# A change to a kernel

A Trainium2 kernel in raw Bass. Each change is traced through the code before it is run; then its result is given, and at the end why.

## The inputs

From the reference program:

~~~python
D_MODEL = 1024
BATCH = 1
SEQ = 256
DEPTH = 1
CTX_LEN = 256
GRID_W = 64
EPS = 1e-6
HG_HEADS = 4
HG_DK = 128
HG_DV = 128
HG_KDIM = HG_HEADS * HG_DK
HG_WIDTH = HG_HEADS * HG_DV
CHUNK = 32
HY_WIDTH = 512
HY_SHORT = 3
HY_EMB = 33
HY_FILTER_HIDDEN = 64
HY_FILTER_SCALE = 0.05
HY_DECAY_TARGET = 1e-2
HY_FAST_PCT = 0.3
HY_SLOW_PCT = 1.5
SPLIT_POINTS = (HG_KDIM, 2 * HG_KDIM, 3 * HG_KDIM, 3 * HG_KDIM + HG_WIDTH,
                3 * HG_KDIM + 2 * HG_WIDTH, 3 * HG_KDIM + 2 * HG_WIDTH + 3 * HY_WIDTH)
IN_WIDTH = 3 * HG_KDIM + 2 * HG_WIDTH + 3 * HY_WIDTH + 2 * D_MODEL
N_GROUPS = 4
EXPERTS_PER_GROUP = 8
TOP_K = 2
D_EXPERT = 512
F32 = jnp.float32
DEPTH_2 = 2
N_EVEN = (DEPTH_2 + 1) // 2
N_ODD = DEPTH_2 // 2
M_HEADS = 4
M_HEAD_DIM = D_MODEL // M_HEADS
M_WIDTH = M_HEADS * M_HEAD_DIM
M_CHUNK = 128
M_CONV = 3
P_WINDOWS = (2, 4, 8, 16)
P_GROUPS = len(P_WINDOWS)
P_GROUP_DIM = D_MODEL // P_GROUPS
P_WIDTH = P_GROUPS * P_GROUP_DIM
N_GATE = 4 * M_HEADS
def setup_inputs(seed=0):
    out = dict(first_inputs(seed))
    for name, value in second_inputs(seed + 1).items():
        if name != "x":
            out[name + "_2"] = value
    return out
def setup_inputs(seed=0):
    import zlib
    import numpy as np
    out = dict(_drawn_inputs(seed))
    spreads = {}
    factors = {'ctx': 7.865,
     'c_ctx': 8.0,
     'ada_b': 2.954,
     'norm1_g': 3.154,
     'hgrn_lb': 4.976,
     'hgrn_norm_g': 6.464,
     'hy_conv_b': 8.0,
     'hy_filt_b1': 3.851,
     'hy_filt_freq1': 5.291,
     'hy_filt_freq2': 6.272,
     'moe_router_g_b': 8.0,
     'moe_router_e_b': 4.723,
     'b_mod_2': 2.702,
     'g_pre_2': 3.625,
     'g_post_2': 6.809,
     'ab_mnorm_2': 8.0,
     'ab_pool_scale_2': 8.0,
     'c_sink_2': 64.0}
    for name, (base, spread) in spreads.items():
        noise = np.random.default_rng([zlib.crc32(name.encode()), seed]).standard_normal(out[name].shape)
        drawn = base * np.exp(spread * noise) if base else spread * noise
        out[name] = __import__('jax').numpy.asarray(drawn.astype(out[name].dtype))
    for name, factor in factors.items():
        out[name] = (out[name] * factor).astype(out[name].dtype)
    return out
~~~

## The kernel

This version passes the check below. Parts that the changes do not touch are left out, as marked.

~~~python
import functools
from contextlib import ExitStack
import numpy as np
import concourse.bass as bass
from concourse import mybir
F32 = mybir.dt.float32
I32 = mybir.dt.int32
ALU = mybir.AluOpType
ACT = mybir.ActivationFunctionType
AXX = mybir.AxisListType.X
P = 128
D = 1024
DT = D // P
T = 256
TT = T // P
T2 = 2 * T
# ... lines 17 to 21 left out
NG, NE, FE = 4, 8, 512
NX = NG * NE
# ... lines 24 to 26 left out
MH, MD = 4, 256
# ... lines 28 to 113 left out
def layout(inputs):
# ... lines 115 to 121 left out
    for n, at in enumerate((0, 64, 32, 96)):
# ... lines 123 to 145 left out
    a["c_w_in_2"] = np.concatenate([w[:, order], w[:, D:D + 512], w[:, D + 512:][:, order]], 1)
# ... lines 147 to 161 left out
        self.tensor, self.words, self.at = tensor, words, 0
# ... lines 163 to 165 left out
        self.at = mark
# ... lines 167 to 177 left out
def bc(ap, shape):
    return ap.broadcast_to(shape)
def build(nc, d, out):
    ctx = ExitStack()
    with ctx:
        def sb(name, shape, dt=F32):
            return ctx.enter_context(nc.sbuf_tensor(name, shape, dt))
        def sem(name):
            return ctx.enter_context(nc.semaphore(name))
        ident = sb("ident", [P, P])
        ones = sb("ones", [P, P])
        epsc = sb("epsc", [P, 1])
# ... lines 190 to 192 left out
        mod1 = sb("mod1", [P, 48, 2])
        mod2 = sb("mod2", [P, 48, 2])
        coef = sb("coef", [P, 2, DT])
        gcoef = sb("gcoef", [P, 2, DT])
        X = sb("X", [P, DT, T2])
        H = sb("H", [P, DT, T2])
        rstd = sb("rstd", [P, 2, P])
# ... lines 200 to 211 left out
        bank = [ctx.enter_context(nc.psum_tensor(f"bank{i}", [P, 512], F32)) for i in range(8)]
        def vec(name, a=0, b=None):
            at, w = COL[name]
            return vecs[:, at + a:at + (w if b is None else b)]
# ... lines 216 to 221 left out
        sq_ready, sumsq_done, std_done, rinv_done, rstd_mm = sem("sq_ready"), sem("sumsq_done"), sem("std_done"), sem("rinv_done"), sem("rstd_mm")
        scaled, hmod = sem("scaled"), sem("hmod")
        small_in = sem("small_in")
        out_done = sem("out_done")
        class Chain:
            def __init__(self, eng, s):
                self.eng, self.s, self.n = eng, s, 0
            def link(self, ins):
                self.n += 1
                ins.then_inc(self.s, 1)
# ... lines 232 to 296 left out
        def chunk_wait(pe, c):
            _, s, turns, _ = chunks[c]
            pe.wait_ge(slot_filled[s], 16 * turns)
        def slot_k(c, k, a, b):
            return slot_ap(chunks[c][1])[:, k * 512 + a:k * 512 + b]
        def slot_w(c, k, a, b):
            return slot_ap(chunks[c][1])[:, k * 1024 + a:k * 1024 + b]
        def load_chunk(sp, c):
            src, s, _, displaced = chunks[c]
            if displaced is not None:
# ... lines 307 to 319 stand in the diff
                if k == DT - 1:
                    mm.then_inc(sumsq_done, 1)
        def norm_spread_pe(pe, n):
            u = norm_use["pe"]
            norm_use["pe"] += 1
            q = n // 4
            pe.wait_ge(rinv_done, u + 1)
            for j in range(4):
                mm = nc.tensor.matmul(bank[NORM_BANK[u]][:, j * q:(j + 1) * q], bc(ident[:, 32 * j:32 * j + 1], [P, P]), rstd[:, u % 2, 0:q],
                                      start=True, stop=True, skip_group_check=True)
            mm.then_inc(rstd_mm, 1)
        def norm_pe(pe, src, n):
            norm_sum_pe(pe, src, n, range(DT))
            norm_spread_pe(pe, n)
        def squares_act(act, src, sq, s):
            for k in range(DT):
                nc.scalar.activation(sq[:, k, s], src[:, k, s], ACT.Square).then_inc(sq_ready, 1)
        def std_act(act, n):
            u = norm_use["act"]
            norm_use["act"] += 1
            act.wait_ge(sumsq_done, STD_BEFORE[u])
            nc.scalar.activation(rstd[:, u % 2, 0:n // 4], bank[NORM_BANK[u]][:, 0:n // 4], ACT.Sqrt, bias=epsc[:], scale=1.0 / D).then_inc(std_done, 1)
        def norm_inv_dve(dve, n):
            u = norm_use["dve"]
            dve.wait_ge(std_done, STD_BEFORE[u])
            nc.vector.reciprocal(rstd[:, u % 2, 0:n // 4], rstd[:, u % 2, 0:n // 4]).then_inc(rinv_done, 1)
        def norm_rows_dve(dve):
            u = norm_use["dve"]
            norm_use["dve"] += 1
            dve.wait_ge(rstd_mm, STD_BEFORE[u])
            return bank[NORM_BANK[u]]
        mod_use = {"act": 0, "dve": 0}
        def coef_dve(chain, g, mod, at_scale, halves):
            for j in halves:
                chain.link(nc.vector.tensor_scalar(coef[:, j, :], mod[:, at_scale:at_scale + DT, j], 1.0, None, ALU.add))
                chain.link(nc.vector.tensor_tensor(coef[:, j, :], coef[:, j, :], g, ALU.mult))
        def modulate_dve(dve, halves):
            rows = norm_rows_dve(dve)
            for k in range(DT):
                for j in halves:
                    s = slice(j * T, (j + 1) * T)
                    at = slice(0, T) if len(halves) == 1 else s
                    mod_use["dve"] += 1
                    nc.vector.scalar_tensor_tensor(out=H[:, k, s], in0=X[:, k, s], scalar=coef[:, j, k:k + 1],
                                                   in1=rows[:, at], op0=ALU.mult, op1=ALU.mult).then_inc(scaled, 1)
        def modulate_act(act, mod, at_shift, halves):
            for k in range(DT):
                for j in halves:
                    s = slice(j * T, (j + 1) * T)
                    mod_use["act"] += 1
                    act.wait_ge(scaled, mod_use["act"])
                    nc.scalar.activation(H[:, k, s], H[:, k, s], ACT.Identity,
                                         bias=mod[:, at_shift + k, j:j + 1]).then_inc(hmod, 1)
# ... lines 373 to 394 left out
        def loads_sync(sp, c):
            if c == 0:
                sp.dma_start(X[:, :, 0:T], d["x"]).then_inc(x_in, 16)
                sp.dma_start(pos, d["pos"]).then_inc(x_in, 16)
            elif c == 1:
                sp.dma_start(X[:, :, T:T2], d["ctx"]).then_inc(ctx_in, 16)
        def loads_act(act):
# ... lines 402 to 406 left out
            act.dma_start(ident[:], d["ident"]).then_inc(vecs_in, 16)
# ... lines 408 to 412 left out
        def mod_rows_pe(pe, m):
# ... lines 414 to 416 left out
            for k in range(DT):
                for g in range(4):
                    mm = nc.tensor.matmul(bank[5][32 * g:32 * g + 32, 0:P], csil[:, m // 12, k, :], slot_k(mod_chunk[m], k, g * P, (g + 1) * P),
                                          start=(k == 0), stop=(k == DT - 1), skip_group_check=True)
            mm.then_inc(mrow_mm, 1)
            last_use[mod_chunk[m]] = (mrow_mm, m + 1)
        def mod_cols_pe(pe, m):
# ... lines 424 to 428 left out
            nc.tensor.transpose(bank[4][:, 0:P], modrow[:, m % 2, :], ident[:]).then_inc(mcol_mm, 1)
        def mod_step_dve(dve, m):
# ... lines 431 to 435 left out
            mod, b, at = (mod1, "ada_b", 4 * m) if m < 12 else (mod2, "bm2", 4 * (m - 12))
            nc.vector.tensor_tensor(mod[:, at:at + 4, :], bank[4][:, 0:P].rearrange("p (g r) -> p g r", r=32)[:, :, 0:2],
                                    bc(vec(b, at, at + 4).unsqueeze(2), [P, 4, 2]), ALU.add).then_inc(mcol_out, 1)
        def mod_pe(pe):
# ... lines 440 to 465 left out
            norm_sum_pe(pe, H, T2, range(DT))
            spectra(1, 2)
            norm_spread_pe(pe, T2)
# ... lines 469 to 471 left out
        def mod_act(act, chain):
# ... lines 473 to 482 left out
            squares_act(act, X, H, slice(0, T2))
# ... lines 484 to 487 left out
            std_act(act, T2)
# ... lines 489 to 496 left out
        def mod_dve(dve, chain):
# ... lines 498 to 519 left out
            nc.vector.tensor_tensor(X[:, :, 0:T], X[:, :, 0:T], pos, ALU.add).then_inc(x_ready, 1)
# ... lines 521 to 524 left out
            nc.vector.tensor_tensor(lbt, lbv, bc(lbc.unsqueeze(1), [P, 2, 8]), ALU.subtract).then_inc(lb_e, 1)
# ... lines 526 to 564 left out
        def proj_first(pe, c, rhs, n, modulated, extra=None):
# ... lines 566 to 569 left out
            for k in range(DT):
                pe.wait_ge(hmod, modulated(k))
# ... lines 572 to 619 left out
        def in1_act(act, chain):
# ... lines 621 to 623 left out
            for dr in range(2):
                for j in range(4):
                    b = next_tile(act)[:].rearrange("p (s t) -> p s t", s=2)
                    nc.scalar.activation(sg[:, :, dr, j, :], b, ACT.Sigmoid)
                    nc.scalar.activation(sn[:, :, dr, j, :], b, ACT.Sigmoid, scale=-1.0).then_inc(proj_out, 1)
# ... lines 629 to 656 left out
        def gla_pe(pe):
# ... lines 658 to 678 left out
            for dr in range(2):
                pe.wait_ge(gq_done, 3 * dr + 2)
                for t in range(TT):
                    for h in range(H1):
                        s = slice(h * T + t * P, h * T + (t + 1) * P)
                        mm = nc.tensor.matmul(bank[n][:, h * P:(h + 1) * P], ge[:, dr, 1, s], ge[:, dr, 0, s], start=True, stop=True,
                                              skip_group_check=True)
# ... lines 686 to 707 left out
            for i in range(NCH):
# ... lines 709 to 720 left out
                for dr in range(2):
                    cidx = i if dr == 0 else NCH - 1 - i
                    for h in range(H1):
                        c0 = (h % 2) * T + cidx * CHUNK
                        mm = nc.tensor.matmul(bank[6 + h // 2][:, c0:c0 + CHUNK], st_all[:, i % 2, dr, h, :],
                                              cum[:, 0, dr, h, cidx * CHUNK:(cidx + 1) * CHUNK], start=False, stop=(i == NCH - 1),
                                              skip_group_check=True)
                mm.then_inc(inter_mm, 1)
            for b in range(2):
                pe.wait_ge(osq_done, b + 1)
                nc.tensor.matmul(bank[4 + b][:], ones[:], dif[:, 0, b * 512:(b + 1) * 512], start=True, stop=True).then_inc(osum_mm, 1)
# ... lines 732 to 734 left out
        def gla_act(act, chain):
            act.dma_start(X[:, :, T:T2], d["ctx_2"]).then_inc(ctx2_in, 16)
            act.dma_start(gmask_f, d["gla_mask"].bitcast(F32)).then_inc(mask_in, 16)
            for dr in range(2):
                for h in range(H1):
                    n = dr * H1 + h
                    nc.scalar.activation(sg[:, :, dr, h, :], sg[:, :, dr, h, :], ACT.Ln, bias=lbc[:, n:n + 1],
                                         scale=omlb[:, n:n + 1]).then_inc(logf_done, 1)
            def raw(n):
                b = next_tile(act)
                nc.scalar.copy(H[:, n, T:T2], b[:, 0:T]).then_inc(proj_out, 1)
# ... lines 746 to 759 left out
            for dr in range(2):
                ins = nc.scalar.copy(st_all[:, 0, dr, :, :].rearrange("p h v -> p (h v)"), bank[4 + dr][:])
            ins.then_inc(st_ready, 1)
            for dr in range(2):
                act.wait_ge(dif_done, 3 + 2 * dr)
                nc.scalar.activation(ge[:, dr, 0, :], dif[:, dr, :], ACT.Exp)
                nc.scalar.activation(ge[:, dr, 1, :], dif[:, dr, :], ACT.Exp, scale=-1.0).then_inc(exp_done, 1)
# ... lines 767 to 776 left out
            for b in range(2):
                nc.scalar.activation(dif[:, 0, b * 512:(b + 1) * 512], bank[6 + b][:], ACT.Square).then_inc(osq_done, 1)
            for b in range(2):
                act.wait_ge(osum_mm, b + 1)
                nc.scalar.activation(dif[:, 1, b * 512:(b + 1) * 512], bank[4 + b][:], ACT.Sqrt, bias=epsc[:], scale=1.0 / DK).then_inc(ostd_done, 1)
        def gla_dve(dve, chain):
# ... lines 783 to 786 left out
            for dr in range(2):
                for h in range(H1):
                    n = dr * H1 + h
                    ins = nc.vector.tensor_scalar(sn[:, :, dr, h, :], sn[:, :, dr, h, :], omlb[:, n:n + 1], None, ALU.mult)
# ... lines 791 to 836 left out
            for i in range(NCH - 1):
                for dr in range(2):
# ... lines 839 to 843 left out
                    for h in range(H1):
                        ins = nc.vector.scalar_tensor_tensor(out=st_all[:, (i + 1) % 2, dr, h, :], in0=st_all[:, i % 2, dr, h, :],
                                                             scalar=etot[:, dr, h * NCH + cidx:h * NCH + cidx + 1],
                                                             in1=bank[2 * (i % 2) + dr][:, h * P:(h + 1) * P], op0=ALU.mult, op1=ALU.add)
                    ins.then_inc(st_ready, 1)
# ... lines 849 to 867 left out
        def hy_pe(pe):
# ... lines 869 to 887 left out
            for j in range(4):
                for m in range(4):
                    mm = nc.tensor.matmul(bank[4 + j][:, 0:T], ys[:, m, j * P:(j + 1) * P], idft[:, m, :],
                                          start=(m == 0), stop=(m == 3), skip_group_check=True)
                mm.then_inc(y_mm, 1)
        def hy_act(act, chain):
# ... lines 894 to 897 left out
            for n in range(8):
                nc.scalar.copy(hyp[:, n, 1:T + 1], H[:, n, T:T2]).then_inc(hy_raw, 1)
# ... lines 900 to 907 left out
        def hy_dve(dve, chain):
            nc.vector.memset(hyp, 0.0).then_inc(conv_done, 1)
            for n in range(12):
# ... lines 911 to 915 left out
                chain.link(nc.vector.tensor_scalar(u, hyp[:, n, 0:T], vec("cw", n, n + 1), vec("cb", n, n + 1), ALU.mult, ALU.add))
                chain.link(nc.vector.scalar_tensor_tensor(out=u, in0=hyp[:, n, 1:T + 1], scalar=vec("cw", 12 + n, 13 + n), in1=u, op0=ALU.mult, op1=ALU.add))
                chain.link(nc.vector.scalar_tensor_tensor(out=u, in0=hyp[:, n, 2:T + 2], scalar=vec("cw", 24 + n, 25 + n), in1=u, op0=ALU.mult, op1=ALU.add))
# ... lines 919 to 930 left out
            for j in range(4):
                dve.wait_ge(y_mm, j + 1)
                y = bank[4 + j][:, 0:T]
                chain.link(nc.vector.scalar_tensor_tensor(out=ybT[:, j, :], in0=hyu[:, j, :], scalar=vec("hyd", j, j + 1), in1=y, op0=ALU.mult, op1=ALU.add))
# ... lines 935 to 944 left out
        def merge_pe(pe):
            for c in (10, 11):
# ... lines 947 to 949 left out
                if c == 10:
                    norm_sum_pe(pe, H, T, range(DT), T)
# ... lines 952 to 956 left out
            for j in range(DT):
                if j >= 2:
                    pe.wait_ge(mix_done, j - 1)
                for half, (c, y) in enumerate(((ca, yaT), (cb, ybT))):
                    for k in range(4):
                        mm = nc.tensor.matmul(bank[4 + j % 2][:, half * T:(half + 1) * T], slot_w(c, k, j * P, (j + 1) * P), y[:, k, :],
                                              start=(k == 0), stop=(k == 3), skip_group_check=True)
# ... lines 964 to 978 left out
            norm_pe(pe, H, T)
        def merge_act(act, chain):
            act.dma_start(m_mask, d["m_mask"]).then_inc(mmask_in, 16)
            act.wait_ge(ctx2_in, 16)
            squares_act(act, X, H, slice(T, T2))
# ... lines 984 to 986 left out
            modulate_act(act, mod2, 0, (1,))
            for k in range(DT):
                act.wait_ge(x1_done, k + 1)
                nc.scalar.activation(H[:, k, 0:T], X[:, k, 0:T], ACT.Square).then_inc(sq_ready, 1)
            std_act(act, T)
        def merge_dve(dve, chain):
            coef_dve(chain, vec("gpre", 0, 8), mod2, 8, (1,))
# ... lines 994 to 997 left out
            for j in range(DT):
# ... lines 999 to 1001 left out
                chain.link(nc.vector.tensor_tensor(mtmp[:, 1, :], ga[:, 1, j, :], b[:, T:T2], ALU.mult))
                ins = nc.vector.tensor_tensor(mix[:, j, :], mtmp[:, 0, :], mtmp[:, 1, :], ALU.add)
                ins.then_inc(mix_done, 1)
                dve.wait_ge(mix_done, j + 1)
            for j in range(DT):
                dve.wait_ge(wo_mm, j + 1)
                nc.vector.scalar_tensor_tensor(out=X[:, j, 0:T], in0=bank[6 + j % 2][:, 0:T], scalar=mod1[:, 16 + j, 0:1],
                                               in1=X[:, j, 0:T], op0=ALU.mult, op1=ALU.add).then_inc(x1_done, 1)
# ... lines 1010 to 1048 left out
        def weave(a, b, na, nb):
            live = [(a, na), (b, nb)]
            while live:
                for g, n in tuple(live):
                    for _ in range(n):
                        if next(g, "end") == "end":
                            live.remove((g, n))
                            break
                        yield
        def norm_sum_turn(pe, s):
# ... lines 1059 to 1065 stand in the diff
            mm.then_inc(a_mm, 1)
        def norm_spread_turn(pe):
            u = norm_use["pe"]
            norm_use["pe"] += 1
            pe.wait_ge(rinv_done, u + 1)
            b = d_turn(pe)
            for j in range(4):
                mm = nc.tensor.matmul(b[:, j * 64:(j + 1) * 64], bc(ident[:, 32 * j:32 * j + 1], [P, P]), rstd[:, u % 2, 0:64], start=True, stop=True, skip_group_check=True)
            mm.then_inc(d_mm, 1)
        def norm_std_turn(act):
            u = norm_use["act"]
            norm_use["act"] += 1
            b = a_take(act)
            nc.scalar.activation(rstd[:, u % 2, 0:64], b[:, 0:64], ACT.Sqrt, bias=epsc[:], scale=1.0 / D).then_inc(a_out, 1)
        def norm_inv_turn(dve):
            u = norm_use["dve"]
            norm_use["dve"] += 1
            dve.wait_ge(a_out, a_seen())
            nc.vector.reciprocal(rstd[:, u % 2, 0:64], rstd[:, u % 2, 0:64]).then_inc(rinv_done, 1)
# ... lines 1085 to 1091 left out
        Q, K, V, O, Z, PU, PG, OUT = (0, 1), (2, 3), (4, 5), (6, 7), (8, 9), (10, 11), (12, 13), (14, 15, 16, 17)
# ... lines 1093 to 1098 left out
        class Mixer:
            def __init__(self, hf, wide):
                self.hf, self.s, self.j = hf, (slice(T, T2) if hf == 0 else slice(0, T)), 1 - hf
                self.ym = ar.take(DT, T) if wide else H[:, :, 0:T]
# ... lines 1103 to 1136 left out
                self.G = slice(2, 4) if hf == 0 else slice(0, 2)
# ... lines 1138 to 1158 left out
        def f_src(i):
# ... lines 1160 to 1164 left out
            words = slice((i - F_AT[n]) * SLOT // 2, (i - F_AT[n] + 1) * SLOT // 2)
# ... lines 1166 to 1182 left out
        def gates_pe(pe, m):
            b = a_turn(pe)
            for k in range(DT):
                pe.wait_ge(hmod, (2 + 3 * m.hf) * DT + k + 1)
                mm = nc.tensor.matmul(b[:, 0:T], gate_w[:, k, :], H[:, k, m.s], start=(k == 0), stop=(k == DT - 1))
            mm.then_inc(a_mm, 1)
        def tiles_pe(pe, m, n, split=True):
            w_wait(pe, m, n)
            for pair in range(2):
                b = a_turn(pe)
                for j in range(2):
                    at = (2 * pair + j) * P
                    for k in range(DT):
                        mm = nc.tensor.matmul(b[:, j * T:(j + 1) * T], w_k(m, n, k, at, at + P), H[:, k, m.s], start=(k == 0), stop=(k == DT - 1), skip_group_check=True)
# ... lines 1197 to 1202 left out
        def rows_pe(pe, m, n):
            w_wait(pe, m, n)
            for t in range(TT):
                b = a_turn(pe)
                at = m.s.start + t * P
                for k in range(DT):
                    mm = nc.tensor.matmul(b[:], H[:, k, at:at + P], w_k(m, n, k, 0, 512), start=(k == 0), stop=(k == DT - 1))
# ... lines 1210 to 1215 left out
        def gate_cols_pe(pe, m):
            pe.wait_ge(w_exp, m.hf + 1)
            b = d_turn(pe)
            for q, src in enumerate((m.gt[3], m.gt[5], m.gt[6], m.gt[7])):
                for c in range(TT):
                    mm = nc.tensor.transpose(b[:, (2 * q + c) * 64:(2 * q + c + 1) * 64], src[0:64, c * P:(c + 1) * P], ident[0:64, 0:64])
            mm.then_inc(d_mm, 1)
            b = d_turn(pe)
            for dr in range(2):
                for h in range(MH):
                    r = 32 * dr + h
                    mm = nc.tensor.matmul(b[:, (dr * MH + h) * 2:(dr * MH + h) * 2 + 2], bc(ident[0:64, r:r + 1], [64, P]), mdec[0:64, m.G],
                                          start=True, stop=True, skip_group_check=True)
            mm.then_inc(d_mm, 1)
            yield
        def mlstm_pe(pe, m, h):
# ... lines 1232 to 1234 left out
            for dr in range(2):
                r = 32 * dr + h
                mm = nc.tensor.matmul(b[:, dr * T:(dr + 1) * T], bc(ident[0:64, r:r + 1], [64, P]), m.negM[0:64, :], start=True, stop=True, skip_group_check=True)
# ... lines 1238 to 1314 left out
        def norm_steps_pe(pe, m):
            norm_sum_turn(pe, m.s)
            yield
            norm_spread_turn(pe)
            yield
# ... lines 1320 to 1345 left out
        def gate_in_act(act, m):
            b = a_take(act)
            nc.scalar.activation(m.gt[0], b[:, 0:T], ACT.Identity, bias=vec("gb")).then_inc(a_out, 1)
        def gate_exp_act(act, chain, m):
            act.wait_ge(g_neg, m.hf + 1)
            chain.link(nc.scalar.activation(m.gt[1], m.gt[1], ACT.Exp))
            nc.scalar.activation(m.gt[1], m.gt[1], ACT.Ln, bias=ones[:, 0:1]).then_inc(g_exp, 1)
# ... lines 1353 to 1358 left out
        def mlstm_act(act, m, h):
            act.wait_ge(xa_done, 4 * m.hf + h + 1)
            for dr in range(2):
                for c in range(TT):
                    s = slice(c * P, (c + 1) * P)
                    ins = nc.scalar.activation(m.xe[:, dr, s], m.xe[:, dr, s], ACT.Exp, bias=mcols[:, 0, m.cg(c), dr, h:h + 1])
            ins.then_inc(xe_done, 1)
# ... lines 1366 to 1370 left out
            for c in range(TT):
                for dr in range(2):
                    ins = nc.scalar.activation(m.kw[:, dr, c, :], b[:, c * MD:(c + 1) * MD], ACT.Copy, scale=mcols[:, 3, m.cg(c), dr, h:h + 1])
            ins.then_inc(a_out, 1)
            yield
            for step in range(2):
                for dr in range(2):
                    c = step if dr == 0 else 1 - step
                    if m.has_cross(step):
# ... lines 1380 to 1383 left out
                        nc.scalar.activation(m.t1[:, dr, :], b[:, 0:MD + 1], ACT.Copy, scale=mcols[:, 1, m.cg(c), dr, h:h + 1]).then_inc(a_out, 1)
# ... lines 1385 to 1399 left out
        def z_act(act, m, hp):
            for t in range(TT):
# ... lines 1402 to 1404 left out
                for hl in range(2):
                    ins = nc.scalar.activation(m.so[:, hl * MD:(hl + 1) * MD], m.hn[hp][:, t, hl * MD:(hl + 1) * MD], ACT.Square, accum_out=m.ss[:, 2 * t + hl:2 * t + hl + 1])
                ins.then_inc(o_sq, 1)
                if t == 1:
                    act.wait_ge(o_sq, 4 * m.hf + 2 * hp + 2)
                    nc.scalar.activation(m.ss, m.ss, ACT.Sqrt, bias=epsc[:], scale=1.0 / MD).then_inc(o_std, 1)
# ... lines 1411 to 1431 left out
        def out_act(act, m):
            for r in range(4):
# ... lines 1434 to 1441 left out
                nc.scalar.activation(H[:, 2 * r:2 * r + 2, m.s], halves, ACT.Square).then_inc(sq_ready, 2)
# ... lines 1443 to 1448 left out
        def next_act(act, m, ready, count, mod, at_shift):
            for k in range(DT):
                act.wait_ge(ready, count + k + 1)
                nc.scalar.activation(H[:, k, m.s], X[:, k, m.s], ACT.Square).then_inc(sq_ready, 1)
            norm_std_turn(act)
            yield
            for k in range(DT):
                mod_use["act"] += 1
                act.wait_ge(scaled, mod_use["act"])
                nc.scalar.activation(H[:, k, m.s], H[:, k, m.s], ACT.Identity, bias=mod[:, at_shift + k, m.j:m.j + 1]).then_inc(hmod, 1)
            yield
        def conv_dve(dve, chain, m, c):
# ... lines 1461 to 1464 left out
            for j in range(2):
# ... lines 1466 to 1469 left out
                ins = nc.vector.scalar_tensor_tensor(out=u, in0=r[:, 2:T + 2], scalar=vec("acv", 32 + n, 33 + n), in1=u, op0=ALU.mult, op1=ALU.add)
                if j == 0:
                    chain.link(ins)
                else:
                    ins.then_inc(raw_done, 1)
# ... lines 1475 to 1488 left out
        def gate_max_dve(dve, chain, m):
            L, V = chain.link, nc.vector
            b, ga_, gm_ = m.gt[2], m.gt[3], m.gt[4]
            for step in range(2 * m.hf, 2 * m.hf + 2):
                for dr in range(2):
                    rows = slice(32 * dr, 32 * dr + 32)
# ... lines 1495 to 1517 left out
        def gate_cols_dve(dve, chain, m):
            L, V = chain.link, nc.vector
            b = d_take(dve)
            for q in range(4):
                v = b[:, q * 128:(q + 1) * 128].rearrange("p (c d h) -> p c d h", c=2, d=2)
                ins = V.tensor_copy(mcols[:, q, m.G, :, :], v[:, :, :, 0:MH])
                if q == 3:
                    ins.then_inc(d_out, 1)
# ... lines 1526 to 1530 left out
        def mlstm_dve(dve, chain, m, h):
# ... lines 1532 to 1536 left out
            V.tensor_tensor(m.xe.rearrange("p d (c t) -> p d c t", t=P), b[:].rearrange("p (d c t) -> p d c t", d=2, t=P),
                            bc(m_mask.unsqueeze(2), shape), ALU.add).then_inc(xa_done, 1)
# ... lines 1539 to 1542 left out
            V.tensor_tensor(m.xe, m.xe, bc(b[:, 0:T].unsqueeze(1), [P, 2, T]), ALU.mult).then_inc(s_done, 1)
# ... lines 1544 to 1608 left out
        def heads_dve(dve, m, hp):
            for hl in range(2):
                b = d_take(dve)
                for j in range(2):
                    n = 4 * hp + 2 * hl + j
                    nc.vector.tensor_scalar(m.ym[:, n, :], b[:, j * T:(j + 1) * T], vec("mng", n, n + 1), None, ALU.mult).then_inc(ym_done, 1)
# ... lines 1615 to 1658 left out
        def mixed_group_dve(dve, m, g):
            b = d_take(dve)
            for j in range(2):
                n = 2 * g + j
                ins = nc.vector.tensor_scalar(m.yp[:, n, :], b[:, j * T:(j + 1) * T], vec("psc", n, n + 1), None, ALU.mult)
            ins.then_inc(d_out, 1)
# ... lines 1665 to 1685 left out
        def post_dve2(dve, chain, m):
# ... lines 1687 to 1690 left out
            rows = d_take(dve)
            scaled_to = {}
            for k in range(DT + 1):
# ... lines 1694 to 1698 left out
                if k >= 1:
                    dve.wait_ge(chain.s, scaled_to[k - 1])
                    V.tensor_tensor(X[:, k - 1, m.s], X[:, k - 1, m.s], m.yo[:, k - 1, :], ALU.add).then_inc(x_new, 1)
            V.sem_inc(d_out, 1)
            yield
        def next_dve(dve, chain, m, g, mod, at_scale):
            coef_dve(chain, g, mod, at_scale, (m.j,))
            norm_inv_turn(dve)
            yield
            rows = d_take(dve)
            for k in range(DT):
                mod_use["dve"] += 1
                nc.vector.scalar_tensor_tensor(out=H[:, k, m.s], in0=X[:, k, m.s], scalar=coef[:, m.j, k:k + 1], in1=rows[:, 0:T],
                                               op0=ALU.mult, op1=ALU.mult).then_inc(scaled, 1)
            dve.wait_ge(scaled, mod_use["dve"])
            nc.vector.sem_inc(d_out, 1)
            yield
# ... lines 1716 to 1720 left out
        hrows = ar.take(TT, D)
# ... lines 1722 to 1746 left out
        def router_pe(pe):
            head = head_pe(pe)
            for k in range(DT):
                pe.wait_ge(hmod, 3 * DT + k + 1)
# ... lines 1751 to 1765 left out
            nc.tensor.matmul(bank[1][:, 0:NX], ones[:], member[:, 1, :], start=False, stop=True).then_inc(place_mm, 1)
            nc.tensor.matmul(bank[0][:, 0:NX], tri, member[:, 0, :], start=True, stop=True)
            nc.tensor.matmul(bank[0][:, NX:2 * NX], ones[:], member[:, 0, :], start=True, stop=False, skip_group_check=True)
            nc.tensor.matmul(bank[0][:, NX:2 * NX], tri, member[:, 1, :], start=False, stop=True, skip_group_check=True).then_inc(place_mm, 1)
            pe.wait_ge(hrow_out, 4)
            pe.wait_ge(lane_out, 1)
            nc.tensor.transpose(bank[2][0:2 * NX, 0:P], key_row, ident[:]).then_inc(lane_mm, 1)
            pe.wait_ge(lane_out, 2)
            nc.tensor.matmul(bank[3][:, 0:NX], bc(vec("lane")[0:NX, :], [NX, P]), ranked[0:NX, :], start=True, stop=True, skip_group_check=True)
            nc.tensor.matmul(bank[3][:, NX:2 * NX], bc(key_col[0:NX, :], [NX, P]), ranked[0:NX, :],
                             start=True, stop=True, skip_group_check=True).then_inc(lane_mm, 1)
# ... lines 1777 to 1783 left out
            for t in range(TT):
                for half in range(2):
                    rows = slice(half * NX, (half + 1) * NX)
# ... lines 1787 to 1791 left out
        def router_act(act, chain):
# ... lines 1793 to 1797 left out
            for n in range(4):
                act.wait_ge(hrow_mm, n + 1)
                nc.scalar.copy(hrows[:, n // 2, (n % 2) * 512:(n % 2 + 1) * 512], bank[2 + n % 2][:]).then_inc(hrow_out, 1)
# ... lines 1801 to 1807 left out
        def router_dve(dve, chain):
# ... lines 1809 to 1827 left out
            V.tensor_tensor(ex4, g4, bc(r1, s4), ALU.subtract).then_inc(rt_x, 1)
# ... lines 1829 to 1840 left out
            for g in range(NG):
                ins = V.tensor_tensor(member[:, :, g * NE:(g + 1) * NE], tm8, bc(oh4[:, :, g:g + 1], s8), ALU.mult)
            ins.then_inc(member_out, 1)
# ... lines 1844 to 1890 left out
        py = acc
# ... lines 1892 to 1933 left out
        def finish(body):
            for _ in body:
                pass
# ... lines 1937 to 1986 left out
        def row_ids_dve(dve, chain):
# ... lines 1988 to 1990 left out
            rows = bc(lane_row.unsqueeze(1), shape)
# ... lines 1992 to 2013 left out
        def sparse_pe(pe, body):
# ... lines 2015 to 2024 left out
            def project(p, b, n, at):
                experts = PASSES[p][1]
                w = P // experts
                for half in range(2):
                    pe.wait_ge(step_in[(n + half) % 4], filled_to[n + half])
                    for k in range(4 * half, 4 * half + 4):
                        for e in range(experts):
                            rows = slice(e * w, (e + 1) * w)
# ... lines 2033 to 2037 left out
            def down(p, n):
                experts = PASSES[p][1]
                w = P // experts
                for half in range(2):
                    pe.wait_ge(step_in[(n + half) % 4], filled_to[n + half])
                    for f in range(2 * half, 2 * half + 2):
                        for side in range(2):
                            for e in range(experts):
                                rows = slice(e * w, (e + 1) * w)
# ... lines 2047 to 2072 left out
        def sparse_act(act, body):
# ... lines 2074 to 2105 left out
            for t in range(TT):
                nc.scalar.activation(acc[:, t, :], acc[:, t, :], ACT.Copy, scale=row_w[:, 0, t:t + 1]).then_inc(rows_scaled, 1)
# ... lines 2108 to 2197 left out
        def body_act(act, chain):
# ... lines 2199 to 2221 left out
            yield from next_act(act, m, x_new, 0, mod2, 24)
# ... lines 2223 to 2225 left out
        def body_dve(dve, chain):
# ... lines 2227 to 2265 left out
            yield from next_dve(dve, chain, m, vec("gpre", 8, 16), mod2, 32)
# ... lines 2267 to 2290 left out
        def dense_pe(pe):
            def filled(j, n):
                pe.wait_ge(dense_filled[j % RING], n)
            def narrow(slot, b0, signal):
                for f in range(4):
                    for k in range(DT):
                        mm = nc.tensor.matmul(bank[b0 + f // 2][:, (f % 2) * T:(f % 2) * T + T], ring[:, slot, k * 512 + f * P:k * 512 + (f + 1) * P],
                                              H[:, k, 0:T], start=(k == 0), stop=(k == DT - 1), skip_group_check=True)
# ... lines 2299 to 2331 left out
        def dense_act(act):
# ... lines 2333 to 2338 left out
            for p in range(NPASS):
                act.dma_start(expert_rows[p * P:(p + 1) * P, :], X[:, 0:2, :].rearrange("p k t -> p (k t)")).then_inc(rows_stored[p % 2], 16)
# ... lines 2341 to 2345 left out
        def dense_dve(dve, chain):
# ... lines 2347 to 2363 left out
            nc.vector.memset(acc, 0.0).then_inc(acc_clear, 1)
            dve.wait_ge(acc_clear, 1)
            hidden(0, 0)
            gather(0, False)
            hidden(1, 1)
            with dve.Fori(1, NX - 1, 2) as e:
                gather(e, True)
                hidden(e + 1, 0)
                gather(e + 1, True)
                hidden(e + 2, 1)
# ... lines 2374 to 2409 stand in the diff
            finish(rows_pe(pe, m, V[0]))
            finish(gate_cols_pe(pe, m))
            finish(weave(both(mlstm_pe(pe, m, 0), mlstm_pe(pe, m, 1)), both(tiles_pe(pe, m, PU[0], False), tiles_pe(pe, m, PU[1], False)), 3, 1))
            finish(rows_pe(pe, m, O[0]))
            finish(rows_pe(pe, m, Z[0]))
            finish(pool_pe(pe, m))
            finish(heads_pe(pe, m, 0))
            finish(tiles_pe(pe, m, Q[1]))
            finish(tiles_pe(pe, m, K[1]))
# ... lines 2419 to 2422 left out
            out = out_pe(pe, m)
            next(out)
            next(out)
            finish(heads_pe(pe, m, 1))
            finish(out)
            finish(norm_steps_pe(pe, m))
            finish(norm_steps_pe(pe, m))
        def mix_act(act, chain):
            m = mixers[1]
# ... lines 2432 to 2438 stand in the diff
            finish(tiles_act(act, m, K[0], raw_act))
            finish(va_act(act, m, 0))
            finish(gate_cols_act(act, m))
            finish(weave(both(mlstm_act(act, m, 0), mlstm_act(act, m, 1)), both(pu_act(act, m, 0, False), pu_act(act, m, 1, False)), 3, 1))
            finish(o_act(act, m, 0))
            finish(z_act(act, m, 0))
            finish(tiles_act(act, m, Q[1], raw_act))
            finish(tiles_act(act, m, K[1], raw_act))
            finish(va_act(act, m, 1))
            finish(weave(both(mlstm_act(act, m, 2), mlstm_act(act, m, 3)), both(pg_act(act, m, 0, False), pg_act(act, m, 1, False)), 3, 1))
            finish(o_act(act, m, 1))
            finish(z_act(act, m, 1))
            finish(out_act(act, m))
            finish(post_act(act, m))
            finish(next_act(act, m, x_new, DT, mod2, 24))
# ... lines 2454 to 2460 stand in the diff
            conv_dve(dve, chain, m, 0)
            gate_scan_dve(dve, chain, m)
            conv_dve(dve, chain, m, 1)
            gate_max_dve(dve, chain, m)
            conv_dve(dve, chain, m, 2)
            gate_arg_dve(dve, chain, m)
            conv_dve(dve, chain, m, 3)
            a_seen(2)
            finish(gate_cols_dve(dve, chain, m))
# ... lines 2470 to 2483 left out
            finish(next_dve(dve, chain, m, vec("gpre", 8, 16), mod2, 32))
        def post_dve(dve, chain, layer, both, at_out):
            L, V = chain.link, nc.vector
            n = T2 if both else T
            for j in range(1 + both):
                L(V.tensor_tensor(gcoef[:, j, :], vec("gpost", 8 * layer, 8 * layer + 8), mod2[:, 24 * layer + 16:24 * layer + 24, j], ALU.mult))
            norm_inv_dve(dve, n)
            dve.wait_ge(proj_out, at_out)
            rows = norm_rows_dve(dve)
            scaled_to = {}
            for k in range(DT + 1):
                if k < DT:
                    for j in range(1 + both):
                        s = slice(j * T, (j + 1) * T)
                        V.scalar_tensor_tensor(out=yo[:, k, s], in0=yo[:, k, s], scalar=gcoef[:, j, k:k + 1], in1=rows[:, s],
# ... lines 2499 to 2501 left out
                if k >= 1:
                    dve.wait_ge(chain.s, scaled_to[k - 1])
                    V.tensor_tensor(X[:, k - 1, 0:n], X[:, k - 1, 0:n], yo[:, k - 1, 0:n], ALU.add).then_inc(x_new, 1)
        ar.to(0)
        yo = ar.take(DT, T2)
        aq = ar.take(DT, T)
        ak = ar.take(2, T2)
# ... lines 2509 to 2518 left out
        def in3_pe(pe):
            proj_first(pe, AT_C, h_x, T, lambda k: 6 * DT + k + 1)
            for n in range(1, 5):
                c = AT_C + n
                chunk_wait(pe, c)
                if n == 2:
                    for j in range(2):
                        proj_tile(pe, c, j, h_all, T2, False)
                    for t in range(4):
# ... lines 2528 to 2530 left out
                        for k in range(DT):
                            mm = nc.tensor.matmul(bank[i % NB][:, 0:256], H[:, k, t * P:(t + 1) * P], slot_k(c, k, 256, 512), start=(k == 0), stop=(k == DT - 1))
# ... lines 2533 to 2545 left out
        def in3_act(act, chain):
# ... lines 2547 to 2550 left out
            for n in range(8):
                b = next_tile(act)
                nc.scalar.activation(aq[:, n, :], b[:, 0:T], ACT.Copy, scale=AD ** -0.5).then_inc(proj_out, 1)
# ... lines 2554 to 2562 left out
        def in3_dve(dve, chain):
# ... lines 2564 to 2576 left out
        pr = ar.take(NPB, 2, T2)
# ... lines 2578 to 2584 left out
        def half_rows(a):
            return slice(AD * a, AD * a + AD)
        def att_pe(pe):
            for w in range(NW + 3):
                if w < NW:
# ... lines 2590 to 2595 left out
                    for a in range(2):
                        nc.tensor.matmul(s0[a][:], aq[half_rows(a), i, t * P:(t + 1) * P], ak[half_rows(a), m, :], start=True, stop=False, skip_group_check=True)
                    o = (1 - t) * P
                    for a in range(2):
                        nc.tensor.matmul(s0[a][:, o:o + P], ident[:], am[:, t, :], start=False, stop=True, skip_group_check=True).then_inc(as_mm, 1)
                if 0 <= w - 2 < NW:
# ... lines 2602 to 2605 left out
                    for a in range(2):
                        for s in range(4):
                            mm = nc.tensor.transpose(bank[4 + a][:, s * P:(s + 1) * P], pr[:, v % NPB, a, s * P:(s + 1) * P], ident[:])
                        mm.then_inc(pT_mm, 1)
                if w >= 3:
# ... lines 2611 to 2615 left out
                    for s in range(4):
                        for a in range(2):
                            kv = 2 * m + a
                            mm = nc.tensor.matmul(bank[6 + i % 2][half_rows(a), t * P:(t + 1) * P], av[:, s, kv * AD:(kv + 1) * AD], pT[:, v % 2, a, s, :],
                                                  start=(s == 0), stop=(s == 3), skip_group_check=True)
                    mm.then_inc(pv_mm, 1)
        def att_act(act, chain):
            for w in range(NW + 2):
                if w < NW:
# ... lines 2625 to 2627 left out
                    for a in range(2):
                        u = 2 * w + a
                        act.wait_ge(amax_done, u + 1)
                        nc.scalar.activation(pr[:, w % NPB, a, :], bank[2 * (w % 2) + a][:], ACT.Exp, bias=amx[:, u:u + 1], accum_out=asum[:, u:u + 1])
                        nc.scalar.activation(asink[:, u:u + 1], sink_b[:, heads[a]:heads[a] + 1], ACT.Exp, bias=amx[:, u:u + 1]).then_inc(p_exp, 1)
# ... lines 2633 to 2639 left out
        def att_dve(dve, chain):
            L, V = chain.link, nc.vector
            for w in range(NW + 1):
# ... lines 2643 to 2649 left out
                if w >= 1:
                    v = w - 1
                    for a in range(2):
# ... lines 2653 to 2655 left out
                        L(V.reciprocal(arec[:, u:u + 1], arec[:, u:u + 1]))
# ... lines 2657 to 2661 left out
        def out3_pe(pe):
            for n in range(2):
                c = AT_CO + n
                chunk_wait(pe, c)
                for j in range(4):
                    proj_tile(pe, c, j, lambda k: az[:, k, :], T, j == 3)
                    if 4 * n + j >= 2:
                        norm_sum_pe(pe, H, T, (4 * n + j - 2,))
            norm_sum_pe(pe, H, T, (DT - 2, DT - 1))
            norm_spread_pe(pe, T)
        def out3_act(act, chain):
            for n in range(DT):
                b = next_tile(act)
                nc.scalar.activation(H[:, n, 0:T], b[:, 0:T], ACT.Square).then_inc(sq_ready, 1)
                nc.scalar.copy(yo[:, n, 0:T], b[:, 0:T]).then_inc(proj_out, 1)
            std_act(act, T)
        def out3_dve(dve, chain):
# ... lines 2679 to 2685 stand in the diff
        def _(act):
            chain = Chain(act, act_step)
            loads_act(act)
            for n, (_, f, _) in enumerate(RUN):
                if f is not None:
                    f(act, chain)
                stage_end(act, "act")
        @block.vector
        def _(dve):
# ... lines 2695 to 2709 left out
        def _(sp):
# ... lines 2711 to 2718 left out
            for k in range(DT):
                sp.wait_ge(x_new, 2 * DT + k + 1)
                sp.dma_start(out[:, k, :], X[:, k, 0:T]).then_inc(out_done, 16)
            sp.wait_ge(stage_done, 3 * N_STAGES)
            sp.wait_ge(out_done, 16 * DT)
def kernel(**inputs):
# ... lines 2725 to 2733 left out
    return np.ascontiguousarray(got.transpose(2, 1, 0).reshape(1, T, D))
~~~

## The check

Each version is built for the chip and then run in the instruction-level simulator with its race detector on. The run must end, and the outputs must be finite and agree with the reference within bounds. A version can fail by a data race, a semaphore race, a deadlock, NaN or inf, wrong values, a read of memory that it has not written, or a refusal by the build. The simulator fills memory that was never written with NaN and refuses most reads of bytes that still belong to an earlier tile. The race detector takes semaphore waits and drains, with what follows from them, as order. Queue order serves between TensorE's matmuls and transposes, except in the row-tile case below; on another engine it does not order a compute instruction's write after an earlier compute instruction's read, whatever the distance. It also counts as data races, when nothing orders them, two engines on one PSUM bank and 32-partition quadrant, reads included; two matmuls from different row tiles of one tiling mode into one bank and quadrant; and two Pool instructions in which different Q7 cores both read or both write the same 16 partitions, the cores being counted from each operand's start partition. A wait on an engine's compute instruction covers its earlier compute instructions. Most reads of SBUF or PSUM bytes last written under another tensor's name are refused, padding included.

## Change 1, to the kernel above

~~~diff
--- before.py
+++ after.py
@@ -307,13 +307,14 @@
                 sp.wait_ge(*last_use[displaced])
             sp.dma_start(slot_ap(s), src).then_inc(slot_filled[s], 16)
         norm_use = {"pe": 0, "act": 0, "dve": 0}
-        NORM_BANK = (7, 6, 1, None, None, 0, None, None, None, 7)
+        NORM_BANK = (7, 6, 1, None, None, 4, 5, None, None, 7)
+        WEIGHTED = 6
         STD_BEFORE = [sum(b is not None for b in NORM_BANK[:u + 1]) for u in range(len(NORM_BANK))]
         def norm_sum_pe(pe, src, n, ks, lo=0):
             u = norm_use["pe"]
             q = n // 4
             for k in ks:
-                pe.wait_ge(sq_ready, DT * u + k + 1)
+                pe.wait_ge(sq_ready, DT * (u - (u > WEIGHTED)) + k + 1)
                 for j in range(4):
                     mm = nc.tensor.matmul(bank[NORM_BANK[u]][32 * j:32 * j + 32, 0:q], ones[:, 0:32], src[:, k, lo + j * q:lo + (j + 1) * q],
                                           start=(k == 0), stop=(k == DT - 1), skip_group_check=True)
@@ -1059,7 +1060,7 @@
             u = norm_use["pe"]
             b = a_turn(pe)
             for k in range(DT):
-                pe.wait_ge(sq_ready, DT * u + k + 1)
+                pe.wait_ge(sq_ready, DT * (u - (u > WEIGHTED)) + k + 1)
                 for j in range(4):
                     at = s.start + j * 64
                     mm = nc.tensor.matmul(b[32 * j:32 * j + 32, 0:64], ones[:, 0:32], H[:, k, at:at + 64], start=(k == 0), stop=(k == DT - 1), skip_group_check=True)
@@ -2374,36 +2375,90 @@
             gather(NX - 1, True)
             nc.vector.sem_inc(moe_ring_free, 2)
         accT_mm, accT_out = sem("accT_mm"), sem("accT_out")
-        x_first = sem("x_first")
+        std2_in = sem("std2_in")
+        x_at = [k + max(0, k - 1) + 1 for k in range(DT)]
+        weighted_at = [2 * k + 3 for k in range(DT - 1)] + [2 * DT]
+        weighted_sq = hrows.rearrange("p t n -> p (t n)").rearrange("p (k t) -> p k t", t=T)
+        Q_TOK = T // 4
+        ROWS_BANK = 6
+        rn_x, rn_h = rstd[:, (WEIGHTED - 1) % 2, 0:Q_TOK], rstd[:, WEIGHTED % 2, 0:Q_TOK]
         def last1_pe(pe):
             for j in range(DT):
                 if j >= 4:
-                    pe.wait_ge(accT_out, j - 3)
+                    pe.wait_ge(accT_out, x_at[j - 4])
                 for t in range(TT):
                     mm = nc.tensor.transpose(bank[j % 4][:, t * P:(t + 1) * P], acc[:, t, j * P:(j + 1) * P], ident[:])
                 mm.then_inc(accT_mm, 1)
-            norm_pe(pe, H, T)
-        def last1_act(act, chain):
-            act.wait_ge(accT_out, DT)
-            squares_act(act, X, H, slice(0, T))
+            norm_sum_pe(pe, H, T, range(DT))
+            for k in range(DT):
+                pe.wait_ge(accT_out, weighted_at[k])
+                for j in range(4):
+                    mm = nc.tensor.matmul(bank[NORM_BANK[WEIGHTED]][32 * j:32 * j + 32, 0:Q_TOK], ones[:, 0:32], weighted_sq[:, k, j * Q_TOK:(j + 1) * Q_TOK],
+                                          start=(k == 0), stop=(k == DT - 1), skip_group_check=True)
+            mm.then_inc(sumsq_done, 1)
+            norm_use["pe"] += 2
+            pe.wait_ge(rinv_done, WEIGHTED + 1)
+            for at, r in ((T, rn_h), (0, rn_x)):
+                for j in range(4):
+                    mm = nc.tensor.matmul(bank[ROWS_BANK][:, at + j * Q_TOK:at + (j + 1) * Q_TOK], bc(ident[:, 32 * j:32 * j + 1], [P, P]), r,
+                                          start=True, stop=True, skip_group_check=True)
+                mm.then_inc(rstd_mm, 1)
+        def last1_act(act):
+            for k in range(DT):
+                act.wait_ge(accT_out, x_at[k])
+                nc.scalar.activation(H[:, k, 0:T], X[:, k, 0:T], ACT.Square).then_inc(sq_ready, 1)
             std_act(act, T)
+            norm_use["act"] += 1
+            act.wait_ge(std2_in, 1)
+            nc.scalar.activation(rn_h, rn_h, ACT.Sqrt, bias=epsc[:], scale=1.0 / D).then_inc(std_done, 1)
+            for k in range(DT):
+                mod_use["act"] += 1
+                act.wait_ge(scaled, mod_use["act"])
+                nc.scalar.activation(H[:, k, 0:T], H[:, k, 0:T], ACT.Identity, bias=mod2[:, k, 0:1]).then_inc(hmod, 1)
         def last1_dve(dve, chain):
+            L, V = chain.link, nc.vector
+            def weighted(k):
+                dve.wait_ge(accT_out, x_at[k])
+                V.scalar_tensor_tensor(out=weighted_sq[:, k, :], in0=X[:, k, 0:T], scalar=gcoef[:, 0, k:k + 1], in1=X[:, k, 0:T],
+                                       op0=ALU.mult, op1=ALU.mult).then_inc(accT_out, 1)
+            coef_dve(chain, vec("gpre", 0, 8), mod2, 8, (0,))
+            L(V.tensor_tensor(coef[:, 0, :], coef[:, 0, :], vec("fng"), ALU.mult))
+            L(V.tensor_tensor(gcoef[:, 0, :], vec("fng"), vec("fng"), ALU.mult))
             for j in range(DT):
                 dve.wait_ge(accT_mm, j + 1)
-                nc.vector.scalar_tensor_tensor(out=X[:, j, 0:T], in0=bank[j % 4][:, 0:T], scalar=mod1[:, 40 + j, 0:1],
-                                               in1=X[:, j, 0:T], op0=ALU.mult, op1=ALU.add).then_inc(accT_out, 1)
+                V.scalar_tensor_tensor(out=X[:, j, 0:T], in0=bank[j % 4][:, 0:T], scalar=mod1[:, 40 + j, 0:1],
+                                       in1=X[:, j, 0:T], op0=ALU.mult, op1=ALU.add).then_inc(accT_out, 1)
+                if j:
+                    weighted(j - 1)
+            weighted(DT - 1)
             norm_inv_dve(dve, T)
-            rows = norm_rows_dve(dve)
+            norm_use["dve"] += 1
+            dve.wait_ge(rinv_done, WEIGHTED)
+            dve.wait_ge(sumsq_done, STD_BEFORE[WEIGHTED])
+            L(V.tensor_tensor(rn_h, bank[NORM_BANK[WEIGHTED]][:, 0:Q_TOK], rn_x, ALU.mult))
+            V.tensor_tensor(rn_h, rn_h, rn_x, ALU.mult).then_inc(std2_in, 1)
+            dve.wait_ge(std_done, STD_BEFORE[WEIGHTED])
+            L(V.reciprocal(rn_h, rn_h))
+            V.tensor_tensor(rn_h, rn_h, rn_x, ALU.mult).then_inc(rinv_done, 1)
+            norm_use["dve"] += 1
+            dve.wait_ge(rstd_mm, STD_BEFORE[WEIGHTED] - 1)
             for k in range(DT):
-                nc.vector.scalar_tensor_tensor(out=X[:, k, 0:T], in0=X[:, k, 0:T], scalar=vec("fng", k, k + 1), in1=rows[:, 0:T],
-                                               op0=ALU.mult, op1=ALU.mult).then_inc(x_first, 1)
+                mod_use["dve"] += 1
+                V.scalar_tensor_tensor(out=H[:, k, 0:T], in0=X[:, k, 0:T], scalar=coef[:, 0, k:k + 1], in1=bank[ROWS_BANK][:, T:T2],
+                                       op0=ALU.mult, op1=ALU.mult).then_inc(scaled, 1)
+            dve.wait_ge(rstd_mm, STD_BEFORE[WEIGHTED])
+            dve.wait_ge(scaled, mod_use["dve"])
+            for k in range(DT):
+                ins = V.scalar_tensor_tensor(out=X[:, k, 0:T], in0=X[:, k, 0:T], scalar=vec("fng", k, k + 1), in1=bank[ROWS_BANK][:, 0:T],
+                                             op0=ALU.mult, op1=ALU.mult)
+            L(ins)
         def both(a, b):
             yield from a
             yield from b
         def mix_pe(pe):
             m = mixers[1]
             wide_from.update(pe_a=turns["pe_a"], pe_d=turns["pe_d"])
-            finish(norm_steps_pe(pe, m))
+            last1_pe(pe)
             gates_pe(pe, m)
             finish(tiles_pe(pe, m, Q[0]))
             finish(tiles_pe(pe, m, K[0]))
@@ -2432,7 +2487,7 @@
             wide_from.update(act_a=turns["act_a"])
             act.dma_start(m.pool_w, d["ab_pool_w_2"].rearrange("g (k p) n -> p (g k) n", p=P)).then_inc(pool_in, 16)
             act.dma_start(m.pool_inv, d["pool_inv"]).then_inc(pool_in, 16)
-            finish(next_act(act, m, x_first, 0, mod2, 0))
+            last1_act(act)
             gate_in_act(act, m)
             gate_exp_act(act, chain, m)
             finish(tiles_act(act, m, Q[0], raw_act))
@@ -2454,7 +2509,7 @@
         def mix_dve(dve, chain):
             m = mixers[1]
             wide_from.update(dve_d=turns["dve_d"])
-            finish(next_dve(dve, chain, m, vec("gpre", 0, 8), mod2, 8))
+            last1_dve(dve, chain)
             ones_dve(m)
             pads_dve(m).then_inc(pads_ready, 1)
             gates_in_dve(dve, chain, m)
@@ -2679,7 +2734,7 @@
             post_dve(dve, chain, 1, False, P13 + 22 + 8)
         RUN = [(mod_pe, mod_act, mod_dve), (in1_pe, in1_act, in1_dve), (gla_pe, gla_act, gla_dve), (hy_pe, hy_act, hy_dve),
                (merge_pe, merge_act, merge_dve), (router_pe, router_act, router_dve), (moe_pe, moe_act, moe_dve),
-               (last1_pe, last1_act, last1_dve), (mix_pe, mix_act, mix_dve), (in3_pe, in3_act, in3_dve), (att_pe, att_act, att_dve), (out3_pe, out3_act, out3_dve)]
+               (mix_pe, mix_act, mix_dve), (in3_pe, in3_act, in3_dve), (att_pe, att_act, att_dve), (out3_pe, out3_act, out3_dve)]
         N_STAGES = len(RUN)
         block = ctx.enter_context(nc.Block())
         @block.scalar
~~~

### Trace

1. The diff, hunk by hunk.
- Hunk 1: `NORM_BANK` entry 5 goes from 0 to 4, entry 6 from None to 5. `WEIGHTED = 6`. The `sq_ready` target in `norm_sum_pe` drops by 8 for u > 6.
- Hunk 2: the same shift in `norm_sum_turn`.
- Hunk 3: `x_first` goes, `std2_in` comes. `last1_*` now compute two norms: banks 0-3 (transposes), 4, 5 (sums), 6 (rows); `weighted_sq` in `hrows`; `rn_x` = `rstd[:,1]`, `rn_h` = `rstd[:,0]`; `coef`, `gcoef`, H, X; semaphores `accT_out`, `sumsq_done`, `std_done`, `rinv_done`, `rstd_mm`, `scaled`, `hmod`. `mix_pe` calls `last1_pe`.
- Hunks 4, 5: `mix_act` and `mix_dve` call `last1_act`, `last1_dve`.
- Hunk 6: the last1 stage and its stage end leave `RUN`.

2. Counts. `STD_BEFORE` was [1,2,3,3,3,4,4,4,4,5] and becomes [1,2,3,3,3,4,5,5,5,6]. `last1` is norm u = 5. `sq_ready`: u = 5 waits 41..48; u = 6 adds no squares, so u = 7 waits 49..56, u = 8 57..64, u = 9 65..72. `out_act` gives 4 x 2 = 8, `next_act` 8, `out3_act` 8, which matches. `norm_use` goes 5 to 7 on each engine: PE `+= 2`, ACT by `std_act` plus one, DVE by two increments.

3. `accT_out`, all from DVE. Order: X0, X1, W0, X2, W1, ..., X7, W6, W7, giving X0=1, X1=2, W0=3, X2=4, W1=5, X3=6, X7=14, W6=15, W7=16. `x_at` = [1,2,4,6,8,10,12,14]; `weighted_at` = [3,5,...,15,16]. Both agree. The PE wait for j = 4 is `x_at[0]` = 1, for j = 7 it is 6, each the read of the bank being reused. `weighted(k)` waits `x_at[k]` on its own write. No cycle arises: X4 needs `accT_mm` 5, which needs only X0.

4. Bank 4. PE sums and raises `sumsq_done` to 4; ACT waits 4, reads bank 4, writes `rn_x`, `std_done` = 4; DVE waits 4, inverts, `rinv_done` = 6. Bank 5: PE raises `sumsq_done` to 5. DVE waits `rinv_done >= 6` (its own reciprocal) and `sumsq_done >= 5`, then reads bank 5. Two `L`-linked or semaphore-linked steps follow: `std2_in` 1, ACT Sqrt, `std_done` 5, reciprocal, product, `rinv_done` = 7, and PE waits `WEIGHTED + 1` = 7. The body of `link` after the increment is left out. Each bank has one engine on it at a time.

5. Values. `rn_x` = 1/sqrt(mean x² + eps). The second norm acts on x·fng·rn_x, whose sum of squares is rn_x²·Σ fng²x²; `weighted_sq` = X·fng²·X and the two products by `rn_x` give that. `rn_h` ends as 1/std2 · rn_x, and `coef` = (1+scale)·gpre·fng, so H = x·fng·rn_x·rstd2·coef as before. `mixers[1]` has `j` = 0, matching half 0 of `mod2`. The arithmetic is unchanged.

6. Bank 6, the spread. The loop is `for at, r in ((T, rn_h), (0, rn_x))`, with `mm.then_inc(rstd_mm, 1)` after each group of four matmuls. Before this stage `rstd_mm` is 3 (u = 0, 1, 2; the turn norms signal `d_mm`). The first group writes columns 256..511 and raises it to 4; the second writes columns 0..255 and raises it to 5. Each output is 128 partitions by 64 columns, so all four quadrants. The old final norm waits `STD_BEFORE[9]`, now 6, which is 5 + 1.

7. The DVE readers of bank 6. The first wait is `dve.wait_ge(rstd_mm, STD_BEFORE[WEIGHTED] - 1)` = 4. Then eight `scalar_tensor_tensor` read `in1=bank[ROWS_BANK][:, T:T2]`. Are these reads ordered against the second matmul group? That group has no PE wait in front of it: the one wait, `rinv_done >= 7`, stands before both groups. DVE reaches `rstd_mm >= 5` only after the eight reads have been issued. So PE's writes to columns 0..255 and DVE's reads of columns 256..511 have no semaphore between them in either direction. The bank is `[P, 512]` fp32, one 2 KiB bank. The Trainium skill, "PSUM — Partial Sum Buffer", states that a different address in the same bank and quadrant still collides when two engines are involved, and the check counts two engines on one bank and quadrant as a data race. The read at k = 0 and the matmul writing `[:, 0:64]` form such an unordered pair, whatever the timing.

8. The in-place scaling of X. `dve.wait_ge(scaled, mod_use["dve"])` covers DVE's own reads of X and the earlier `weighted` reads. ACT's Square reads of X precede `sq_ready`, then `sumsq_done`, which DVE waited on. ACT's writes and PE's reads of H squares are likewise ahead of DVE's overwrite of H, through `sumsq_done >= 5`. These close.

9. `weighted_sq`. `hrows` is 2 x 1024 words, viewed as [8, 256], inside one arena tensor; DVE writes slice k before PE reads it at `weighted_at[k]`. With the stage end removed, it is live in the same stage as the `pool_w`/`pool_inv` DMAs that open `mix_act`, and next to `acc`. Whether those arena ranges overlap `hrows` or `acc` is decided by lines left out.

10. Removed waits. The last1 stage end and `d_turn`/`a_turn` for u = 6 go. One a-turn and one d-turn vanish on producer and consumer alike. The banks that the turns use are left out, so a later PE write into bank 6 against the X-scaling reads cannot be tested. `gates_pe` waits `hmod >= 5·8 + k + 1`, still fed by eight ACT increments. Likely `gcoef[:,0]` was last read in the previous stage; the wait inside `L` is not printed.

11. Operands. Every DVE instruction has at most one PSUM input; all start at partition 0; all are fp32; no new allocation beyond a semaphore swap. Nothing here is illegal for its engine.

12. Weighing. The semaphore counts agree and the arithmetic holds, so deadlock and wrong values are not expected. The fault of step 7 rests on printed lines and holds on every schedule: DVE reads bank 6 after count 4 while PE's second group into the same bank is unordered. The overlaps of steps 9 and 10 are only possible, and would be data races too. The run should stop on a PSUM bank conflict in `last1_dve`.

Verdict before the run: it fails with a data race (chance of passing: 7 in 100).

### Result

The version failed with a data race.

~~~text
PsumBankConflict: PSUM bank conflict (core 0): DVE READ(bank6) and the earlier PE WRITE(bank6) both use PSUM bank 6, partitions 0-31, and nothing orders them: the earlier instruction is PE instruction #3486 and engine DVE is only synchronized with PE instructions through #3482.
Prior Instruction I-10672 :  PE Matmult out=[dt.float32@bank6_set+192:[[512, 128], [1, 64]]] in=[dt.float32@rstd_set+128:[[256, 128], [1, 64]], dt.float32@ident_set+96:[[128, 128], [0, 128]]] start_tensor_calc=True stop_tensor_calc=True tile_size=(128, 128) tile_position=(0, 0)  update:S[rstd_mm]++1
Current Instruction I-4144 : DVE TensorScalarPtr wait:S[rstd_mm]>=4 out=[dt.float32@H_set:[[4096, 128], [1, 256]]] in=[dt.float32@X_set:[[4096, 128], [1, 256]], dt.float32@coef_set:[[16, 128], [1, 1]], dt.float32@bank6_set+256:[[512, 128], [1, 256]]] op0=AluOpType.mult reverse0=False op1=AluOpType.mult reverse1=False apply_transpose=False is_tensor_scalar_addr=False is_scalar_tensor_tensor=True is_tensor_tensor_scan=False negate_second_output=False  update:S[scaled]++1
~~~

## Trying a fix

Step 7 found this fault: DVE's H product waits for `rstd_mm>=4` and reads bank 6 from column 256, while PE #3486 writes column 192, beyond the covered #3482. The first read must wait for both spread groups, count 5; this needs no further bank.

~~~diff
--- before.py
+++ after.py
@@ -2442,5 +2442,5 @@
             V.tensor_tensor(rn_h, rn_h, rn_x, ALU.mult).then_inc(rinv_done, 1)
             norm_use["dve"] += 1
-            dve.wait_ge(rstd_mm, STD_BEFORE[WEIGHTED] - 1)
+            dve.wait_ge(rstd_mm, STD_BEFORE[WEIGHTED])
             for k in range(DT):
                 mod_use["dve"] += 1
~~~

Count 5 is raised by the last of the eight spread matmuls, so every DVE read of bank 6 then follows every PE write of the spread. PE needs nothing from DVE between the two groups, so no deadlock arises. The later wait for the same count becomes redundant. What remains is hidden: a later PE turn on bank 6 before the scaling of X ends, or an arena overlap with `hrows` or `acc`. Both rest on left-out lines, and a pass is more likely than not. Chance of passing: 75 in 100.

The patched version passed the check.

The run confirms that waiting for count 5 before the first H product removes the conflict, and that no other fault shows in the simulator; the patched version was not run on a chip. It cures the fault, and gives up the overlap of the `rn_x` spread group with the H products. Putting that group in a separate bank could keep the overlap. The second wait for the same count now does nothing. The forecast's two remaining risks were guesses at left-out lines.

## Why change 1 failed

The Trainium skill, "PSUM — Partial Sum Buffer", decides the case: two engines on one bank and quadrant need an order, even on disjoint columns.

Before the change, `norm_spread_pe` and `norm_spread_turn` each filled their rows in one group and incremented their semaphore once, after the last matmul, so the reader's wait covered the whole group.

A chip would be harmed where the accesses overlap in time: the page reports `PSUM_COLLISION`, status 1004, and mostly wrong data for the reader.

The trace in hindsight. Steps 6 and 7 decided it and hold. Step 5's closing formula counts `fng` twice: the `coef` it has just defined already holds `fng`, so H is x·rn_x·rstd2·coef, which is what the code computes. Steps 4, 9 and 10 leaned on left-out lines (`link`, the arena ranges, the turn banks), and step 10's "`gcoef[:,0]` was last read in the previous stage" was a guess, and a wrong one: nothing reads `gcoef[:,0]` before `last1_dve`. The patched version keeps `weighted_sq` in `hrows`, does not restore the stage end and still reads bank 6 while scaling X, so the doubts of steps 9 and 10 about the arena and about later writes into bank 6 did not fire in the simulator.

To carry over. When two matmul results with separate semaphore increments are packed into one PSUM bank, check every read by another engine against every matmul into that bank and quadrant, not only against those that write the columns it reads: either the read waits for the matmul's count, or the matmul waits for the read.
